# A change to a kernel

A Trainium2 kernel in Tile for eight cores. Each change is traced through the code before it is run; then its result is given, and at the end why.

## The inputs

From the reference program:

~~~python
D_MODEL = 1024
BATCH = 1
SEQ = 256
DEPTH = 1
GRID_W = 64
CTX_LEN = 256
W_CONV = 1024
CONV_K = 31
W_LRU = 1024
LRU_HEADS = 8
LRU_HEAD_DIM = W_LRU // LRU_HEADS
LRU_CONV_K = 4
LRU_C = 8.0
N_GROUPS = 4
EXPERTS_PER_GROUP = 4
N_EXPERTS = N_GROUPS * EXPERTS_PER_GROUP
TOP_K_IN_GROUP = 2
D_EXPERT = 512
EPS = 1e-6
SPLITS = (W_CONV, 2 * W_CONV, 2 * W_CONV + W_LRU, 2 * W_CONV + 2 * W_LRU, 2 * W_CONV + 2 * W_LRU + D_MODEL)
REC0 = 2 * W_CONV + W_LRU
REC1 = 2 * W_CONV + 2 * W_LRU
IN_COLS = 2 * W_CONV + 2 * W_LRU + 2 * D_MODEL
kernel_name = "hybrid_conformer_rglru_hmoe_prefix_block"
~~~

The reference program's inputs, by name, type and shape, before any split over the cores:

~~~text
x: bfloat16 [1, 256, 1024]
c: bfloat16 [1, 1024]
ctx: bfloat16 [1, 256, 1024]
c_ctx: bfloat16 [1024]
w_ada: bfloat16 [1, 1024, 6144]
b_ada: bfloat16 [1, 6144]
g_mix: bfloat16 [1, 1024]
w_in: bfloat16 [1, 1024, 6144]
b_in: bfloat16 [1, 6144]
conv_w: bfloat16 [1, 31, 1024]
conv_b: bfloat16 [1, 1024]
ln_g: bfloat16 [1, 1024]
ln_b: bfloat16 [1, 1024]
w_pa: bfloat16 [1, 1024, 1024]
lru_conv_w: bfloat16 [1, 4, 1024]
lru_conv_b: bfloat16 [1, 1024]
w_r_f: bfloat16 [1, 8, 128, 128]
b_r_f: bfloat16 [1, 8, 128]
w_i_f: bfloat16 [1, 8, 128, 128]
b_i_f: bfloat16 [1, 8, 128]
lam_f: bfloat16 [1, 1024]
w_r_b: bfloat16 [1, 8, 128, 128]
b_r_b: bfloat16 [1, 8, 128]
w_i_b: bfloat16 [1, 8, 128, 128]
b_i_b: bfloat16 [1, 8, 128]
lam_b: bfloat16 [1, 1024]
w_pb: bfloat16 [1, 1024, 1024]
w_o: bfloat16 [1, 1024, 1024]
g_ffn: bfloat16 [1, 1024]
w_grp: bfloat16 [1, 1024, 4]
b_grp: bfloat16 [1, 4]
w_er: bfloat16 [1, 1024, 16]
b_er: bfloat16 [1, 16]
w_gate: bfloat16 [1, 16, 1024, 512]
w_up: bfloat16 [1, 16, 1024, 512]
w_down: bfloat16 [1, 16, 512, 1024]
g_final: bfloat16 [1024]
~~~

## The kernel

This version passes the check below. Parts that the changes do not touch are left out, as marked.

~~~python
from concourse import mybir
import concourse.bass as bass
DT = mybir.dt
F32, F16, BF16 = DT.float32, DT.float16, DT.bfloat16
ACT = mybir.ActivationFunctionType
OP = mybir.AluOpType
AX = mybir.AxisListType
ALL = ("core_a", "core_b", "hbm")
G8 = [list(range(8))]
C = 96
EPS = 1e-6
def input_shard_spec():
    own = {
        "conv_w": (None, None, ALL),
        "conv_b": (None, ALL),
        "ln_g": (None, ALL),
        "ln_b": (None, ALL),
        "w_pa": (None, None, ALL),
        "lru_conv_w": (None, None, ALL),
        "lru_conv_b": (None, ALL),
        "lam_f": (None, ALL),
        "lam_b": (None, ALL),
# ... lines 23 to 35 left out
def kernel(tc, ins, outs):
    with tc.sbuf_pool(name="sb", bufs=1) as sb, tc.psum_pool(name="ps", bufs=8) as pp:
        with tc.manual_schedule():
            build(tc, ins, outs[0], sb, pp)
def build(tc, ins, out, sb, pp):
    nc = tc.nc
    V, S, T, PL = nc.vector, nc.scalar, nc.tensor, nc.gpsimd
    def t(shape, dt, name, tag=None):
        return sb.tile(shape, dt, name=name, tag=tag or name)
    def bank(name, shape=(128, 512), dt=F32):
        return pp.tile(list(shape), dt, name=name, tag="bank")
    def load(dst, src, after=None, q=nc.sync):
        d = q.dma_start(out=dst, in_=src)
        if after is not None:
            tc.add_manual_dep(d.ins, after.ins.name, mybir.DependencyInfo(mybir.DependencyClass.Sync, mybir.DependencyReason.DATA), reason="keeps the queues free for the exchange")
        return d
    cc_sb = t([128, 2, 8], BF16, "cc_sb")
    pr1 = t([56, 128], BF16, "pr1")
    prA = t([42, 128], BF16, "prA")
    prB = t([2, 128], BF16, "prB")
    prC = t([4, 128], BF16, "prC")
    xin = t([128, 4, 1024], BF16, "xin")
    dact = t([128, 4], F32, "dact")
    eps_t = t([128, 1], F32, "eps_t")
    wm = t([128, 512], F16, "wm")
    V.memset(eps_t[:], EPS)
    V.memset(wm[:], 0.0)
    load(cc_sb[:, 0, :], ins["c"][0].rearrange("(p k) -> p k", k=8))
    load(cc_sb[:, 1, :], ins["c_ctx"][:].rearrange("(p k) -> p k", k=8), q=S)
    S.activation(dact[:, 0:1], eps_t[:], ACT.Tanh)
    def load_x(b):
        load(xin[:, b, :], (ins["ctx"] if b < 2 else ins["x"])[0, (b % 2) * 128:(b % 2) * 128 + 128, :])
    load_x(0)
    load_x(1)
    load(pr1[0:48, :], ins["b_ada"][0].rearrange("(r c) -> r c", c=128), q=S)
    load(pr1[48:56, :], ins["g_mix"][0].rearrange("(r c) -> r c", c=128), q=S)
    load(prA[0:31, :], ins["conv_w"][0], q=S)
    pid = nc.partition_id()
    wada = ins["w_ada"][0].rearrange("(p k) c -> p k c", k=8)
    wa1 = t([128, 8, 256], BF16, "wa1")
    load(wa1[:], wada[:, :, bass.ds(pid * 256, 256)])
    load_x(2)
    load_x(3)
    win = ins["w_in"][0].rearrange("(k p) c -> p k c", p=128)
    w_in = [t([128, 8, 128], BF16, f"win{j}") for j in range(6)]
    wa2 = t([128, 8, 512], BF16, "wa2")
    pr3 = t([19, 128], BF16, "pr3")
    xo = t([128, 2, 128], BF16, "xo")
    wr16 = t([128, 20], BF16, "wr16")
# ... lines 85 to 90 left out
    def load_win(j, after=None):
        load(w_in[j][:], win[:, :, bass.ds(pid * 128 + j * 1024, 128)], after)
    def load_expert(n, e, after=None):
        w = {"w_gate": wgt, "w_up": wup, "w_down": wdn}[n][e]
        load(w[:], ins[n][0, e].rearrange("(k p) f -> p k f", p=128), after)
    a1r = t([128, 8, 4], F32, "a1r")
# ... lines 97 to 102 left out
    st5r = t([128, 8, 42], F32, "st5r")
    xs_all = t([128, 8, 256], F16, "xs_all")
    xres = t([128, 8, 32], F32, "xres")
# ... lines 106 to 109 left out
    o_b = t([128, 8, 256], BF16, "o_b")
    dsts = [a1r, a2r, lbr, st2r, y_all, s_all, m_all, st5r, xs_all, xres, r6, r6b, jr, o_a, o_b]
    with tc.collective(replica_groups=G8, shared_outs=[d[:] for d in dsts], sems=len(dsts)) as cc:
        sem = {id(d): s for d, s in zip(dsts, cc.sems)}
        def gather(dst, src, a2a=False, rows=(0, 128)):
            kw = dict(rearrange="R p S f -> S p R f") if a2a else dict(repeat="R p f -> S p R f")
            d = dst[rows[0]:rows[1]]
            inc = cc.remote_dma_broadcast_einops(d, src, remote_sem=sem[id(dst)], **kw)
            cc.wait_inc(sem[id(dst)], inc, acquire=[d])
        ones32 = t([128, 128], F32, "ones32")
        V.memset(ones32[:], 1.0)
        id32 = t([128, 128], F32, "id32")
        PL.memset(id32[:], 0.0)
        PL.affine_select(out=id32[:], in_=id32[:], compare_op=OP.not_equal, fill=1.0, base=0, pattern=[[-1, 128]], channel_multiplier=1)
        load(prB[0:1, :], ins["lam_f"][:], q=PL)
        load(prB[1:2, :], ins["lam_b"][:], q=PL)
        load(prA[31:35, :], ins["lru_conv_w"][0], q=PL)
        load(prA[36:42, :], ins["b_in"][0].rearrange("(j c) -> j c", j=6)[:, bass.ds(pid * 128, 128)], q=PL)
        load(prA[35:36, :], ins["lru_conv_b"][:], q=PL)
        for i, n in enumerate(("b_r_f", "b_i_f", "b_r_b", "b_i_b")):
            load(prC[i:i + 1, :], ins[n][0], q=PL)
        id16 = t([128, 128], F16, "id16")
        V.tensor_copy(id16[:], id32[:])
        idb = t([128, 128], BF16, "idb")
        V.tensor_copy(idb[:], id32[:])
        ones16 = t([128, 128], F16, "ones16")
        V.memset(ones16[:], 1.0)
        inv16 = t([128, 1], F16, "inv16")
        V.memset(inv16[:], 1.0 / 1024)
        quarter = t([128, 1], F32, "quarter")
        V.memset(quarter[:], 0.25)
        xrp = t([128, 2, 259], F16, "xrp")
        V.memset(xrp[:, :, 0:2], 0.0)
        V.memset(xrp[:, :, 258:259], 0.0)
        zp = t([128, 4, 94], F16, "zp")
        V.memset(zp[:, :, 0:15], 0.0)
        V.memset(zp[:, :, 79:94], 0.0)
        wbank = bank("wbank")
        def warm(n):
            for _ in range(n):
                T.matmul(wbank[:], wm[:, 0:128], wm[:], start=True, stop=True)
        cf = t([128, 2, 8], F32, "cf")
        V.tensor_scalar(cf[:], cc_sb[:], scalar1=0.5, scalar2=None, op0=OP.mult)
        cth = t([128, 2, 8], F32, "cth")
        S.activation(cth[:], cf[:], ACT.Tanh)
        sc16 = t([128, 8, 2], F16, "sc16")
        V.scalar_tensor_tensor(sc16[:].rearrange("p k v -> p v k"), cth[:], 1.0, cf[:], op0=OP.add, op1=OP.mult)
        ss = t([128, 5], F32, "ss")
        rs = t([128, 4], F32, "rs")
        rl = t([128, 4], F32, "rl")
        dr = t([128, 4, 128], F16, "dr")
        junk = t([128, 2, 1024], F16, "junk")
        def sq_act(b, lo, hi, col):
            S.activation(junk[:, 0, lo:hi], xin[:, b, lo:hi], ACT.Square, accum_out=ss[:, col:col + 1])
        def sq_dve(b, lo, hi, col):
            V.scalar_tensor_tensor(junk[:, 1, lo:hi], xin[:, b, lo:hi], 1.0, xin[:, b, lo:hi], op0=OP.mult, op1=OP.mult, accum_out=ss[:, col:col + 1])
        sq_act(0, 0, 1024, 0)
        sq_dve(1, 0, 1024, 1)
        warm(8)
        ptp = bank("ptp", (128, 1024), BF16)
        T.transpose(ptp[:, 0:2], prB[:], idb[0:2, 0:2])
        ptB = t([128, 2], F32, "ptB")
        V.tensor_copy(ptB[:], ptp[:, 0:2])
        lab = t([128, 2], F32, "lab")
        S.activation(lab[:], ptB[:], ACT.Abs)
        lex = t([128, 2], F32, "lex")
        S.activation(lex[:], lab[:], ACT.Exp, scale=-1.0)
        lmx = t([128, 2], F32, "lmx")
        V.tensor_scalar(lmx[:], ptB[:], scalar1=-1.0, scalar2=0.0, op0=OP.mult, op1=OP.max)
        S.activation(dact[:, 1:2], lex[:, 0:1], ACT.Sqrt)
        pa1 = bank("pa1")
        for b in range(2):
            for k in range(8):
                T.matmul(pa1[:, 2 * b:2 * b + 2], wa1[:, k, b * 128:b * 128 + 128], sc16[:, k, :], start=(k == 0), stop=(k == 7))
        a1s = t([128, 4], F32, "a1s")
        e1 = V.tensor_copy(a1s[:], pa1[:, 0:4])
        gather(a1r, a1s[:])
        for j in (3, 1, 0):
            load_win(j, e1)
        for i, n in enumerate(("w_r_f", "w_i_f", "w_r_b", "w_i_b")):
            load(wg_lru[:, i, :], ins[n][0, 0])
        load_win(2)
        load(pr3[0:8, :], ins["g_ffn"][0].rearrange("(r c) -> r c", c=128))
        load(pr3[8:16, :], ins["g_final"][:].rearrange("(r c) -> r c", c=128))
        load(pr3[16:17, :], ins["conv_b"][:])
        load(pr3[17:18, :], ins["ln_g"][:])
        load(pr3[18:19, :], ins["ln_b"][:])
        load_win(4)
        load_win(5)
        for n in ("w_pb", "w_pa", "w_o"):
            load(wp[n][:], ins[n][0].rearrange("(k p) c -> p k c", p=128))
        load(xo[:], ins["x"][0].rearrange("(b p) d -> p b d", p=128)[:, :, bass.ds(pid * 128, 128)])
        load(wr16[:, 0:4], ins["w_grp"][0])
        load(wr16[:, 4:20], ins["w_er"][0])
        load(br[:, 0:4], ins["b_grp"][:])
        load(br[:, 4:20], ins["b_er"][:])
        T.transpose(ptp[:, 128:184], pr1[:], idb[0:56, 0:56])
        T.transpose(ptp[:, 256:298], prA[:], idb[0:42, 0:42])
        S.activation(rl[:, 0:2], ss[:, 0:2], ACT.Sqrt, bias=eps_t[:], scale=1.0 / 1024)
        V.reciprocal(rs[:, 0:2], rl[:, 0:2])
        for b in range(2):
            V.tensor_scalar(dr[:, b, :], id16[:], scalar1=rs[:, b:b + 1], scalar2=None, op0=OP.mult)
        pt1 = t([128, 56], F32, "pt1")
        V.tensor_copy(pt1[:], ptp[:, 128:184])
        ptA = t([128, 42], F32, "ptA")
        V.tensor_copy(ptA[:], ptp[:, 256:298])
        sq_act(2, 0, 1024, 2)
        sq_dve(3, 0, 512, 3)
        sq_act(3, 512, 1024, 4)
        V.tensor_add(ss[:, 3:4], ss[:, 3:4], ss[:, 4:5])
        S.activation(rl[:, 2:4], ss[:, 2:4], ACT.Sqrt, bias=eps_t[:], scale=1.0 / 1024)
        V.reciprocal(rs[:, 2:4], rl[:, 2:4])
        for b in (2, 3):
            V.tensor_scalar(dr[:, b, :], id16[:], scalar1=rs[:, b:b + 1], scalar2=None, op0=OP.mult)
        ptAh = t([128, 42], F32, "ptAh")
        V.tensor_scalar(ptAh[:], ptA[:], scalar1=0.5, scalar2=None, op0=OP.mult)
        a1 = t([128, 16, 2], F32, "a1")
        V.tensor_add(a1[:], a1r[:].rearrange("p r (b v) -> p (r b) v", v=2), pt1[:, 0:16].unsqueeze(2).broadcast_to([128, 16, 2]))
        g1 = t([128, 8, 2], F32, "g1")
        V.scalar_tensor_tensor(g1[:], a1[:, 8:16, :], 1.0, pt1[:, 48:56].unsqueeze(2).broadcast_to([128, 8, 2]), op0=OP.add, op1=OP.mult)
        warm(3)
        hx = t([128, 8, 512], F16, "hx")
        for q in range(2):
            v = 1 - q
            lo = 256 * q
            for kk in range(4):
                tp = bank(f"tp{q}{kk}", (128, 2, 256))
                for k2 in range(2):
                    k = kk * 2 + k2
                    for b in range(2):
                        T.matmul(tp[:, k2, b * 128:b * 128 + 128], xin[:, 2 * q + b, k * 128:k * 128 + 128], dr[:, 2 * q + b, :], start=True, stop=True)
                for k in (kk * 2, kk * 2 + 1):
                    if kk % 2 == 0:
                        S.activation(hx[:, k, lo:lo + 256], tp[:, k % 2, :], ACT.Identity, bias=a1[:, k, v:v + 1], scale=g1[:, k, v:v + 1])
                    else:
                        V.tensor_scalar(hx[:, k, lo:lo + 256], tp[:, k % 2, :], scalar1=g1[:, k, v:v + 1], scalar2=a1[:, k, v:v + 1], op0=OP.mult, op1=OP.add)
            if q == 0:
                T.transpose(ptp[:, 384:388], prC[:], idb[0:4, 0:4])
        def pcol(i, half=False):
            return (ptAh if half else ptA)[:, i:i + 1]
        dg = t([128, 35, 128], BF16, "dg")
        for i in range(4):
            V.tensor_scalar(dg[:, 31 + i, :], idb[:], scalar1=pcol(31 + i), scalar2=None, op0=OP.mult)
        for lo_, hi_ in ((0, 8), (8, 16), (16, 24), (24, 31)):
            PL.tensor_tensor(out=dg[:, lo_:hi_, :], in0=idb[:].unsqueeze(1).broadcast_to([128, hi_ - lo_, 128]), in1=ptA[:, lo_:hi_].unsqueeze(2).broadcast_to([128, hi_ - lo_, 128]), op=OP.mult)
        ptCh = t([128, 4], F32, "ptCh")
        V.tensor_scalar(ptCh[:], ptp[:, 384:388], scalar1=0.5, scalar2=None, op0=OP.mult)
        lln = t([128, 2], F32, "lln")
        S.activation(lln[:], lex[:], ACT.Ln, bias=ones32[:, 0:1])
        S.activation(dact[:, 2:3], lln[:, 0:1], ACT.Tanh)
        def proj(j, lo, n, ps):
            for k in range(8):
                T.matmul(ps, w_in[j][:, k, :], hx[:, k, lo:lo + n], start=(k == 0), stop=(k == 7))
        pxr = bank("pxr")
        proj(3, 0, 256, pxr[:, 0:256])
        proj(3, 256, 256, pxr[:, 256:512])
        V.tensor_scalar(xrp[:, :, 2:258], pxr[:].rearrange("p (s n) -> p s n", s=2), scalar1=pcol(39), scalar2=None, op0=OP.add)
        pv = bank("pv")
        proj(1, 256, 256, pv[:, 0:256])
        thv = t([128, 256], F32, "thv")
        S.activation(thv[:], pv[:, 0:256], ACT.Tanh, bias=pcol(37, True), scale=0.5)
        pxc = bank("pxc")
        for i in range(4):
            T.matmul(pxc[:].rearrange("p (s n) -> p s n", s=2), dg[:, 31 + i, :], xrp[:, :, i:i + 256], start=(i == 0), stop=(i == 3))
        xc = t([128, 512], F16, "xc")
        V.tensor_scalar(xc[:], pxc[:], scalar1=pcol(35), scalar2=None, op0=OP.add)
        sp = t([128, 2], F32, "sp")
        V.tensor_add(sp[:], lmx[:], lln[:])
        m4 = t([128, 2], F32, "m4")
        V.tensor_scalar(m4[:], sp[:], scalar1=-4.0, scalar2=None, op0=OP.mult)
        pu = bank("pu")
        proj(0, 256, 256, pu[:, 0:256])
        th, a_, bx, e2, sq = {}, {}, {}, {}, {}
        def gate(i):
            pg = bank(f"pg{i}")
            T.matmul(pg[:], wg_lru[:, i, :], xc[:], start=True, stop=True)
            th[i] = t([128, 512], F32, f"th{i}")
            S.activation(th[i][:], pg[:], ACT.Tanh, bias=ptCh[:, i:i + 1], scale=0.5)
        def a_of(d):
            a_[d] = t([128, 512], F32, f"a{d}")
            S.activation(a_[d][:], th[2 * d][:], ACT.Exp, bias=m4[:, d:d + 1], scale=m4[:, d:d + 1])
        def e2_of(d):
            e2[d] = t([128, 512], F32, f"e2{d}")
            PL.tensor_mul(e2[d][:], a_[d][:], a_[d][:])
        def bx_of(d):
            bx[d] = t([128, 512], F32, f"bx{d}")
            V.scalar_tensor_tensor(bx[d][:], th[2 * d + 1][:], 1.0, xc[:], op0=OP.add, op1=OP.mult)
        uh = t([128, 256], F32, "uh")
        V.tensor_scalar(uh[:], pu[:, 0:256], scalar1=0.5, scalar2=pcol(36, True), op0=OP.mult, op1=OP.add)
        V.scalar_tensor_tensor(zp[:, :, 15:79], thv[:].rearrange("p (r n) -> p r n", r=4), 1.0, uh[:].rearrange("p (r n) -> p r n", r=4), op0=OP.add, op1=OP.mult)
        gate(0)
        a_of(0)
        e2_of(0)
        gate(1)
        py = bank("py")
        yg = t([128, 256], F32, "yg")
        y2 = t([128, 256], F32, "y2")
        y3 = t([128, 256], F32, "y3")
        gate(2)
        gate(3)
        proj(2, 256, 256, py[:, 0:256])
        V.tensor_scalar(yg[:], py[:, 0:256], scalar1=pcol(38), scalar2=None, op0=OP.add)
        bx_of(0)
        S.activation(y2[:], yg[:], ACT.Square)
        V.scalar_tensor_tensor(y3[:], y2[:], 1.0 / 0.044715, yg[:], op0=OP.add, op1=OP.mult)
        a_of(1)
        e2_of(1)
        thy = t([128, 256], F32, "thy")
        S.activation(thy[:], y3[:], ACT.Tanh, scale=0.7978845608028654 * 0.044715)
        S.activation(dact[:, 3:4], thy[:, 0:1], ACT.Sqrt, bias=eps_t[:], scale=0.0)
        bx_of(1)
        gy = t([128, 256], F32, "gy")
        V.scalar_tensor_tensor(gy[:], thy[:], 1.0, yg[:], op0=OP.add, op1=OP.mult)
        pz = bank("pz")
        for i in range(31):
            T.matmul(pz[:, 0:256].rearrange("p (r n) -> p r n", r=4), dg[:, i, :], zp[:, :, i:i + 64], start=(i == 0), stop=(i == 30))
        pp3 = bank("pp3", (128, 1024), BF16)
        T.transpose(pp3[:, 0:19], pr3[:], idb[0:19, 0:19])
        pt3 = t([128, 19], F32, "pt3")
        V.tensor_copy(pt3[:], pp3[:, 0:19])
        pt3h = t([128, 3], F32, "pt3h")
        V.tensor_scalar(pt3h[:], pt3[:, 16:19], scalar1=0.5, scalar2=None, op0=OP.mult)
        dlg = t([128, 128], F16, "dlg")
        V.tensor_scalar(dlg[:], id16[:], scalar1=pt3h[:, 1:2], scalar2=None, op0=OP.mult)
        zc = t([128, 256], F16, "zc")
        V.tensor_scalar(zc[:], pz[:, 0:256], scalar1=pt3[:, 16:17], scalar2=None, op0=OP.add)
        zq = t([128, 256], BF16, "zq")
        S.activation(zq[:], zc[:], ACT.Square)
        for d in range(2):
            sq[d] = e2[d]
            S.activation(sq[d][:], e2[d][:], ACT.Sqrt, bias=quarter[:], scale=-0.25)
        pst = bank("pst")
        for b in range(2):
            T.matmul(pst[:, b:b + 1], zc[:, b * 128:b * 128 + 128], inv16[:], start=True, stop=True)
        for b in range(2):
            T.matmul(pst[:, 2 + b:3 + b], zq[:, b * 128:b * 128 + 128], inv16[:], start=True, stop=True)
        st2 = t([128, 4], F32, "st2")
        e2i = V.tensor_copy(st2[:], pst[:, 0:4])
        gather(st2r, st2[:])
        load(wa2[:], wada[:, :, bass.ds(pid * 512 + 2048, 512)], e2i)
        PL.tensor_mul(bx[0][:], bx[0][:], sq[0][:])
        PL.tensor_mul(bx[1][:], bx[1][:], sq[1][:])
        h0, h1 = th[0], th[2]
        pgab = bank("pgab")
        proj(4, 256, 256, pgab[:, 0:256])
        proj(5, 256, 256, pgab[:, 256:512])
        pgr = bank("pgr")
        T.matmul(pgr[:, 0:128], ones16[:], dlg[:], start=True, stop=True)
        grow = t([128, 128], F16, "grow")
        S.activation(grow[:], pgr[:, 0:128], ACT.Identity)
        pa2 = bank("pa2")
        for b in range(4):
            for k in range(8):
                T.matmul(pa2[:, 2 * b:2 * b + 2], wa2[:, k, b * 128:b * 128 + 128], sc16[:, k, :], start=(k == 0), stop=(k == 7))
        warm(6)
        mom = t([128, 4], F32, "mom")
        V.tensor_reduce(mom[:], st2r[:].rearrange("p r c -> p c r"), axis=AX.X, op=OP.add)
        msq = t([128, 2], F32, "msq")
        V.tensor_mul(msq[:], mom[:, 0:2], mom[:, 0:2])
        var = t([128, 2], F32, "var")
        V.tensor_sub(var[:], mom[:, 2:4], msq[:])
        V.tensor_scalar(var[:], var[:], scalar1=0.0, scalar2=None, op0=OP.max)
        V.tensor_tensor_scan(h0[:], a_[0][:], bx[0][:], 0.0, op0=OP.mult, op1=OP.add)
        sd = t([128, 2], F32, "sd")
        S.activation(sd[:], var[:], ACT.Sqrt, bias=eps_t[:])
        S.activation(dact[:, 3:4], sd[:, 0:1], ACT.Tanh)
        tha = t([128, 256], F32, "tha")
        thb = t([128, 256], F32, "thb")
        S.activation(thb[:], pgab[:, 256:512], ACT.Tanh, bias=pcol(41, True), scale=0.5)
        S.activation(tha[:], pgab[:, 0:256], ACT.Tanh, bias=pcol(40, True), scale=0.5)
        ab = t([128, 4], F32, "ab")
        V.reciprocal(ab[:, 0:2], sd[:])
# ... lines 382 to 385 left out
        pab = bank("pab")
        T.matmul(pab[:], grow[:], dab[:].rearrange("p i n -> p (i n)"), start=True, stop=True)
        V.tensor_tensor_scan(h1[:, 0:256][:, ::-1], a_[1][:, 0:256][:, ::-1], bx[1][:, 0:256][:, ::-1], 0.0, op0=OP.mult, op1=OP.add)
        zl = t([128, 256], F32, "zl")
        V.tensor_mul(zl[:], zc[:], pab[:, 0:256])
        zh = t([128, 256], F32, "zh")
        V.scalar_tensor_tensor(zh[:], pab[:, 256:512], pt3h[:, 2:3], zl[:], op0=OP.add, op1=OP.add)
        V.tensor_tensor_scan(h1[:, 256:512][:, ::-1], a_[1][:, 256:512][:, ::-1], bx[1][:, 256:512][:, ::-1], h1[:, 0:1], op0=OP.mult, op1=OP.add)
        zt = t([128, 256], F32, "zt")
        S.activation(zt[:], zh[:], ACT.Tanh)
        s16 = t([128, 256], F16, "s16")
        e3 = V.scalar_tensor_tensor(s16[:], zt[:], 1.0, zh[:], op0=OP.add, op1=OP.mult)
        gather(s_all, s16[:])
        hs = t([128, 256], F32, "hs")
        V.tensor_add(hs[:], h0[:, 256:512], h1[:, 256:512])
        yb = t([128, 256], F16, "yb")
        e3 = V.scalar_tensor_tensor(yb[:], hs[:], 0.5, gy[:], op0=OP.mult, op1=OP.mult)
        gather(y_all, yb[:])
        a2s = t([128, 4], F32, "a2s")
        V.tensor_copy(a2s[:], pa2[:, 0:8].rearrange("p (b v) -> p b v", v=2)[:, :, 0])
        gather(a2r, a2s[:])
        load_expert("w_gate", 0, e3)
        S.activation(dact[:, 0:1], zt[:, 0:1], ACT.Sqrt, bias=eps_t[:], scale=0.0)
        pxo = bank("pxo", (128, 1024), BF16)
        for b in range(2):
            T.transpose(pxo[:, b * 128:b * 128 + 128], xo[:, b, :], idb[:])
        xt = t([128, 256], F32, "xt")
        V.tensor_copy(xt[:], pxo[:, 0:256])
# ... lines 414 to 416 left out
        V.tensor_scalar(br32[:], br[:], scalar1=0.125, scalar2=None, op0=OP.mult)
        pm = bank("pm")
        pmb = bank("pmb")
        warm(8)
        for k in range(8):
            T.matmul(pm[:, 0:256], wp["w_pa"][:, k, :], s_all[:, k, :], start=(k == 0), stop=(k == 7))
        for k in range(8):
            T.matmul(pmb[:, 0:256], wp["w_pb"][:, k, :], y_all[:, k, :], start=(k == 0), stop=(k == 7))
        ma = t([128, 256], F32, "ma", tag="y2")
        V.scalar_tensor_tensor(ma[:], tha[:], 1.0, pm[:, 0:256], op0=OP.add, op1=OP.mult)
        a2 = t([128, 32], F32, "a2")
        V.tensor_add(a2[:], a2r[:].rearrange("p r b -> p (r b)"), pt1[:, 16:48])
        ow = t([128, 3], F32, "ow")
        V.tensor_copy(ow[:, 2:3], a2[:, bass.ds(pid + 8, 1)])
        shb = t([128, 128], F32, "shb")
        V.tensor_scalar(shb[:], ones32[:], scalar1=ow[:, 2:3], scalar2=None, op0=OP.mult)
# ... lines 433 to 452 left out
        PL.affine_select(out=tri[:], in_=ones16[:], compare_op=OP.is_gt, fill=0.0, base=0, pattern=[[1, 128]], channel_multiplier=-1)
# ... lines 454 to 479 left out
        e5 = V.tensor_copy(st5[:], prt[:, 0:42])
        gather(st5r, st5[:])
        gather(xs_all, xsn[:])
        gather(xres, x2[:].rearrange("p (s n) -> p s n", s=8), a2a=True)
        load_expert("w_gate", 1, e5)
        load_expert("w_up", 1)
        load_expert("w_down", 0)
        load_expert("w_down", 1)
        lb = t([128, 20], F32, "lb")
        V.tensor_reduce(lb[:], lbr[:].rearrange("p r c -> p c r"), axis=AX.X, op=OP.add)
        lg = t([128, 2, 21], F32, "lg")
        V.tensor_reduce(lg[:].rearrange("p b c -> p (b c)"), st5r[:].rearrange("p r c -> p c r"), axis=AX.X, op=OP.add)
        r2l = t([128, 2], F32, "r2l")
        S.activation(r2l[:], lg[:, :, 20], ACT.Sqrt, bias=eps_t[:], scale=1.0 / 1024)
        S.activation(dact[:, 1:2], r2l[:, 0:1], ACT.Exp)
        r2 = t([128, 2], F32, "r2")
        V.reciprocal(r2[:], r2l[:])
        lo = t([128, 2, 20], F32, "lo")
        for b in range(2):
            V.scalar_tensor_tensor(lo[:, b, :], lg[:, b, 0:20], r2[:, b:b + 1], lb[:], op0=OP.mult, op1=OP.add)
        gm = t([128, 2], F32, "gm")
        V.tensor_reduce(gm[:], lo[:, :, 0:4], axis=AX.X, op=OP.max)
        gd = t([128, 2, 4], F32, "gd")
        V.tensor_sub(gd[:], lo[:, :, 0:4], gm[:].unsqueeze(2).broadcast_to([128, 2, 4]))
        pen = t([128, 2, 4], F32, "pen")
        V.tensor_scalar(pen[:], gd[:], scalar1=0.0, scalar2=-3e38, op0=OP.is_lt, op1=OP.mult)
        em = t([128, 2, 16], F32, "em")
        V.tensor_add(em[:].rearrange("p b (g e) -> p b g e", g=4), lo[:, :, 4:20].rearrange("p b (g e) -> p b g e", g=4), pen[:].unsqueeze(3).broadcast_to([128, 2, 4, 4]))
        top = t([128, 2, 8], F32, "top")
        for b in range(2):
            V.max(top[:, b, :], em[:, b, :])
        emo = em[:, :, bass.ds(pid * 2, 2)]
        ge = t([128, 2, 4], F32, "ge")
        S.activation(ge[:], gd[:], ACT.Exp)
        mo = t([128, 2, 2], F16, "mo")
        V.tensor_tensor(mo[:], emo, top[:, :, 1:2].broadcast_to([128, 2, 2]), op=OP.is_ge)
        warm(14)
        ppos = bank("ppos")
        T.matmul(ppos[:, 0:2], tri[:], mo[:, 0, :], start=True, stop=True)
        T.matmul(ppos[:, 2:4], tri[:], mo[:, 1, :], start=True, stop=False)
        T.matmul(ppos[:, 2:4], ones16[:], mo[:, 0, :], start=False, stop=True)
        posm = t([128, 2, 2], F32, "posm")
        V.scalar_tensor_tensor(posm[:], ppos[:, 0:4].rearrange("p (b e) -> p b e", b=2), 1.0, mo[:], op0=OP.add, op1=OP.mult)
        def gather_mat(p):
            pm_ = t([128, 2, 2 * C], F16, f"P{p}", tag="P")
            for b in range(2):
                for e in range(2):
                    V.tensor_scalar(pm_[:, b, e * C:e * C + C], iot[:, p * C:p * C + C], scalar1=posm[:, b, e:e + 1], scalar2=r2[:, b:b + 1], op0=OP.is_equal, op1=OP.mult)
            return pm_
        P0 = gather_mat(0)
        d12 = t([128, 2], F32, "d12")
        V.tensor_sub(d12[:], top[:, :, 1], top[:, :, 0])
        ed = t([128, 2], F32, "ed")
        S.activation(ed[:], d12[:], ACT.Exp)
        S.activation(dact[:, 0:1], ed[:, 0:1], ACT.Silu)
        def weights():
            gs = t([128, 2], F32, "gs")
            V.tensor_reduce(gs[:], ge[:], axis=AX.X, op=OP.add)
            den = t([128, 2], F32, "den")
            V.scalar_tensor_tensor(den[:], ed[:], 1.0, gs[:], op0=OP.add, op1=OP.mult)
            w1 = t([128, 2], F32, "w1")
            V.reciprocal(w1[:], den[:])
# ... lines 542 to 566 left out
        def scatter_mat(p):
            pc_ = t([128, 2, 2, C], F16, f"Pc{p}", tag="Pc")
            for b in range(2):
                for e in range(2):
                    V.tensor_scalar(pc_[:, b, e, :], iot[:, p * C:p * C + C], scalar1=posm[:, b, e:e + 1], scalar2=st["cb"][:, b, e:e + 1], op0=OP.is_equal, op1=OP.mult)
            return pc_
# ... lines 573 to 619 left out
        def write0(k, ps):
            if k % 4 < 2:
                V.tensor_scalar(acc[:, :, k, :], ps.rearrange("p (s n) -> p s n", s=8), scalar1=a2[:, 24 + k:25 + k], scalar2=None, op0=OP.mult)
            else:
                S.activation(acc[:, :, k, :], ps.rearrange("p (s n) -> p s n", s=8), ACT.Identity, scale=a2[:, 24 + k:25 + k])
# ... lines 625 to 635 left out
        with tc.If(most > C):
            accx = t([128, 8, 256], F32, "accx", tag="xin")
            accb = t([128, 8, 8, 32], F16, "accb", tag="wa1")
            def write1(k, ps):
                V.tensor_scalar(accx[:, k, :], ps, scalar1=a2[:, 24 + k:25 + k], scalar2=None, op0=OP.mult)
            def write2(k, ps):
                V.scalar_tensor_tensor(accb[:, :, k, :], ps.rearrange("p (s n) -> p s n", s=8), a2[:, 24 + k:25 + k], accx[:, k, :].rearrange("p (s n) -> p s n", s=8), op0=OP.mult, op1=OP.add)
            for p, wr in ((1, write1), (2, write2)):
                moe_back(p, moe_front(p, gather_mat(p)), scatter_mat(p), wr)
            gather(r6b, accb[:].rearrange("p s k n -> p s (k n)"), a2a=True)
            pfx = bank("pfx")
            for r in range(8):
                T.matmul(pfx[:, 0:256], id16[:], r6b[:, r, :], start=(r == 0), stop=(r == 7))
            V.tensor_add(xres[:].rearrange("p k n -> p (k n)"), pfx[:, 0:256], xres[:].rearrange("p k n -> p (k n)"))
        gather(jr, a1s[:])
        S.activation(dact[:, 2:3], eps_t[:], ACT.Sqrt)
        pf = bank("pf")
        for r in range(8):
            T.matmul(pf[:, 0:256], id16[:], r6[:, r, :], start=(r == 0), stop=(r == 7))
        xf = t([128, 8, 32], F32, "xf")
        V.tensor_add(xf[:].rearrange("p k n -> p (k n)"), pf[:, 0:256], xres[:].rearrange("p k n -> p (k n)"))
        xfq = t([128, 8, 32], F16, "xfq")
        S.activation(xfq[:], xf[:], ACT.Square, scale=1.0 / 32)
        xf16 = t([128, 8, 32], F16, "xf16")
        V.tensor_copy(xf16[:], xf[:])
        pss = bank("pss")
        for k in range(8):
            for q in range(4):
                T.matmul(pss[32 * q:32 * q + 32, 0:1], xfq[:, k, :], ones16[:, 0:1], start=(k == 0), stop=(k == 7))
        pyo = bank("pyo")
        for k in range(8):
            q = k // 2
            T.matmul(pyo[32 * q:32 * q + 32, (k % 2) * 128:(k % 2) * 128 + 128], xf16[:, k, :], gfd[:, k, :], start=True, stop=True)
        rfl = t([128, 1], F32, "rfl")
        S.activation(rfl[:], pss[:, 0:1], ACT.Sqrt, bias=eps_t[:])
        rf = t([128, 1], F32, "rf")
        V.reciprocal(rf[:], rfl[:])
# ... lines 673 to 681 left out
~~~

## The check

Each version is built for the chip and then run in the instruction-level simulator with its race detector on. The run must end, and the outputs must be finite and agree with the reference within bounds. A version can fail by a data race, a semaphore race, a deadlock, NaN or inf, wrong values, a read of memory that it has not written, or a refusal by the build. The simulator fills memory that was never written with NaN and refuses most reads of bytes that still belong to an earlier tile. Tile gives a tile its slot at its first write; tiles of one tag take their slots in the order in which the code first writes them, while other ready work may be reordered; a deadlock over slots is found when the kernel is built.

## Change 1, to the kernel above

~~~diff
--- before.py
+++ after.py
@@ -65,15 +65,16 @@
     S.activation(dact[:, 0:1], eps_t[:], ACT.Tanh)
     def load_x(b):
         load(xin[:, b, :], (ins["ctx"] if b < 2 else ins["x"])[0, (b % 2) * 128:(b % 2) * 128 + 128, :])
-    load_x(0)
-    load_x(1)
+    load(prB[0:1, :], ins["lam_f"][:], q=S)
+    load(prB[1:2, :], ins["lam_b"][:], q=S)
     load(pr1[0:48, :], ins["b_ada"][0].rearrange("(r c) -> r c", c=128), q=S)
     load(pr1[48:56, :], ins["g_mix"][0].rearrange("(r c) -> r c", c=128), q=S)
-    load(prA[0:31, :], ins["conv_w"][0], q=S)
+    load_x(0)
     pid = nc.partition_id()
     wada = ins["w_ada"][0].rearrange("(p k) c -> p k c", k=8)
     wa1 = t([128, 8, 256], BF16, "wa1")
     load(wa1[:], wada[:, :, bass.ds(pid * 256, 256)])
+    load_x(1)
     load_x(2)
     load_x(3)
     win = ins["w_in"][0].rearrange("(k p) c -> p k c", p=128)
@@ -121,8 +122,7 @@
         id32 = t([128, 128], F32, "id32")
         PL.memset(id32[:], 0.0)
         PL.affine_select(out=id32[:], in_=id32[:], compare_op=OP.not_equal, fill=1.0, base=0, pattern=[[-1, 128]], channel_multiplier=1)
-        load(prB[0:1, :], ins["lam_f"][:], q=PL)
-        load(prB[1:2, :], ins["lam_b"][:], q=PL)
+        load(prA[0:31, :], ins["conv_w"][0], q=PL)
         load(prA[31:35, :], ins["lru_conv_w"][0], q=PL)
         load(prA[36:42, :], ins["b_in"][0].rearrange("(j c) -> j c", j=6)[:, bass.ds(pid * 128, 128)], q=PL)
         load(prA[35:36, :], ins["lru_conv_b"][:], q=PL)
@@ -163,20 +163,21 @@
             S.activation(junk[:, 0, lo:hi], xin[:, b, lo:hi], ACT.Square, accum_out=ss[:, col:col + 1])
         def sq_dve(b, lo, hi, col):
             V.scalar_tensor_tensor(junk[:, 1, lo:hi], xin[:, b, lo:hi], 1.0, xin[:, b, lo:hi], op0=OP.mult, op1=OP.mult, accum_out=ss[:, col:col + 1])
-        sq_act(0, 0, 1024, 0)
-        sq_dve(1, 0, 1024, 1)
-        warm(8)
         ptp = bank("ptp", (128, 1024), BF16)
+        warm(4)
         T.transpose(ptp[:, 0:2], prB[:], idb[0:2, 0:2])
+        warm(6)
         ptB = t([128, 2], F32, "ptB")
         V.tensor_copy(ptB[:], ptp[:, 0:2])
+        sq_act(0, 0, 1024, 0)
         lab = t([128, 2], F32, "lab")
         S.activation(lab[:], ptB[:], ACT.Abs)
         lex = t([128, 2], F32, "lex")
         S.activation(lex[:], lab[:], ACT.Exp, scale=-1.0)
+        S.activation(dact[:, 1:2], lex[:, 0:1], ACT.Sqrt)
+        sq_act(1, 512, 1024, 4)
         lmx = t([128, 2], F32, "lmx")
         V.tensor_scalar(lmx[:], ptB[:], scalar1=-1.0, scalar2=0.0, op0=OP.mult, op1=OP.max)
-        S.activation(dact[:, 1:2], lex[:, 0:1], ACT.Sqrt)
         pa1 = bank("pa1")
         for b in range(2):
             for k in range(8):
@@ -204,30 +205,25 @@
         load(br[:, 0:4], ins["b_grp"][:])
         load(br[:, 4:20], ins["b_er"][:])
         T.transpose(ptp[:, 128:184], pr1[:], idb[0:56, 0:56])
-        T.transpose(ptp[:, 256:298], prA[:], idb[0:42, 0:42])
+        sq_dve(1, 0, 512, 1)
+        pt1 = t([128, 56], F32, "pt1")
+        V.tensor_copy(pt1[:], ptp[:, 128:184])
+        V.tensor_add(ss[:, 1:2], ss[:, 1:2], ss[:, 4:5])
         S.activation(rl[:, 0:2], ss[:, 0:2], ACT.Sqrt, bias=eps_t[:], scale=1.0 / 1024)
         V.reciprocal(rs[:, 0:2], rl[:, 0:2])
         for b in range(2):
             V.tensor_scalar(dr[:, b, :], id16[:], scalar1=rs[:, b:b + 1], scalar2=None, op0=OP.mult)
-        pt1 = t([128, 56], F32, "pt1")
-        V.tensor_copy(pt1[:], ptp[:, 128:184])
-        ptA = t([128, 42], F32, "ptA")
-        V.tensor_copy(ptA[:], ptp[:, 256:298])
         sq_act(2, 0, 1024, 2)
-        sq_dve(3, 0, 512, 3)
-        sq_act(3, 512, 1024, 4)
-        V.tensor_add(ss[:, 3:4], ss[:, 3:4], ss[:, 4:5])
+        a1 = t([128, 16, 2], F32, "a1")
+        V.tensor_add(a1[:], a1r[:].rearrange("p r (b v) -> p (r b) v", v=2), pt1[:, 0:16].unsqueeze(2).broadcast_to([128, 16, 2]))
+        g1 = t([128, 8, 2], F32, "g1")
+        V.scalar_tensor_tensor(g1[:], a1[:, 8:16, :], 1.0, pt1[:, 48:56].unsqueeze(2).broadcast_to([128, 8, 2]), op0=OP.add, op1=OP.mult)
+        sq_dve(3, 0, 1024, 3)
         S.activation(rl[:, 2:4], ss[:, 2:4], ACT.Sqrt, bias=eps_t[:], scale=1.0 / 1024)
         V.reciprocal(rs[:, 2:4], rl[:, 2:4])
         for b in (2, 3):
             V.tensor_scalar(dr[:, b, :], id16[:], scalar1=rs[:, b:b + 1], scalar2=None, op0=OP.mult)
-        ptAh = t([128, 42], F32, "ptAh")
-        V.tensor_scalar(ptAh[:], ptA[:], scalar1=0.5, scalar2=None, op0=OP.mult)
-        a1 = t([128, 16, 2], F32, "a1")
-        V.tensor_add(a1[:], a1r[:].rearrange("p r (b v) -> p (r b) v", v=2), pt1[:, 0:16].unsqueeze(2).broadcast_to([128, 16, 2]))
-        g1 = t([128, 8, 2], F32, "g1")
-        V.scalar_tensor_tensor(g1[:], a1[:, 8:16, :], 1.0, pt1[:, 48:56].unsqueeze(2).broadcast_to([128, 8, 2]), op0=OP.add, op1=OP.mult)
-        warm(3)
+        warm(2)
         hx = t([128, 8, 512], F16, "hx")
         for q in range(2):
             v = 1 - q
@@ -244,7 +240,13 @@
                     else:
                         V.tensor_scalar(hx[:, k, lo:lo + 256], tp[:, k % 2, :], scalar1=g1[:, k, v:v + 1], scalar2=a1[:, k, v:v + 1], op0=OP.mult, op1=OP.add)
             if q == 0:
-                T.transpose(ptp[:, 384:388], prC[:], idb[0:4, 0:4])
+                pts = bank("pts", (128, 1024), BF16)
+                T.transpose(pts[:, 0:42], prA[:], idb[0:42, 0:42])
+                T.transpose(pts[:, 128:132], prC[:], idb[0:4, 0:4])
+                ptA = t([128, 42], F32, "ptA")
+                V.tensor_copy(ptA[:], pts[:, 0:42])
+                ptAh = t([128, 42], F32, "ptAh")
+                V.tensor_scalar(ptAh[:], ptA[:], scalar1=0.5, scalar2=None, op0=OP.mult)
         def pcol(i, half=False):
             return (ptAh if half else ptA)[:, i:i + 1]
         dg = t([128, 35, 128], BF16, "dg")
@@ -253,26 +255,28 @@
         for lo_, hi_ in ((0, 8), (8, 16), (16, 24), (24, 31)):
             PL.tensor_tensor(out=dg[:, lo_:hi_, :], in0=idb[:].unsqueeze(1).broadcast_to([128, hi_ - lo_, 128]), in1=ptA[:, lo_:hi_].unsqueeze(2).broadcast_to([128, hi_ - lo_, 128]), op=OP.mult)
         ptCh = t([128, 4], F32, "ptCh")
-        V.tensor_scalar(ptCh[:], ptp[:, 384:388], scalar1=0.5, scalar2=None, op0=OP.mult)
+        V.tensor_scalar(ptCh[:], pts[:, 128:132], scalar1=0.5, scalar2=None, op0=OP.mult)
         lln = t([128, 2], F32, "lln")
         S.activation(lln[:], lex[:], ACT.Ln, bias=ones32[:, 0:1])
         S.activation(dact[:, 2:3], lln[:, 0:1], ACT.Tanh)
         def proj(j, lo, n, ps):
             for k in range(8):
                 T.matmul(ps, w_in[j][:, k, :], hx[:, k, lo:lo + n], start=(k == 0), stop=(k == 7))
-        pxr = bank("pxr")
-        proj(3, 0, 256, pxr[:, 0:256])
-        proj(3, 256, 256, pxr[:, 256:512])
-        V.tensor_scalar(xrp[:, :, 2:258], pxr[:].rearrange("p (s n) -> p s n", s=2), scalar1=pcol(39), scalar2=None, op0=OP.add)
+        pxr, pxc = [bank("pxr0"), bank("pxr1")], []
+        xc = t([128, 512], F16, "xc")
         pv = bank("pv")
-        proj(1, 256, 256, pv[:, 0:256])
         thv = t([128, 256], F32, "thv")
-        S.activation(thv[:], pv[:, 0:256], ACT.Tanh, bias=pcol(37, True), scale=0.5)
-        pxc = bank("pxc")
-        for i in range(4):
-            T.matmul(pxc[:].rearrange("p (s n) -> p s n", s=2), dg[:, 31 + i, :], xrp[:, :, i:i + 256], start=(i == 0), stop=(i == 3))
-        xc = t([128, 512], F16, "xc")
-        V.tensor_scalar(xc[:], pxc[:], scalar1=pcol(35), scalar2=None, op0=OP.add)
+        for h in range(2):
+            proj(3, 256 * h, 256, pxr[h][:, 0:256])
+            V.tensor_scalar(xrp[:, h, 2:258], pxr[h][:, 0:256], scalar1=pcol(39), scalar2=None, op0=OP.add)
+        for h in range(2):
+            pxc.append(bank(f"pxc{h}"))
+            for i in range(4):
+                T.matmul(pxc[h][:, 0:256], dg[:, 31 + i, :], xrp[:, h, i:i + 256], start=(i == 0), stop=(i == 3))
+            V.tensor_scalar(xc[:, 256 * h:256 * h + 256], pxc[h][:, 0:256], scalar1=pcol(35), scalar2=None, op0=OP.add)
+            if h == 0:
+                proj(1, 256, 256, pv[:, 0:256])
+                S.activation(thv[:], pv[:, 0:256], ACT.Tanh, bias=pcol(37, True), scale=0.5)
         sp = t([128, 2], F32, "sp")
         V.tensor_add(sp[:], lmx[:], lln[:])
         m4 = t([128, 2], F32, "m4")
@@ -306,38 +310,38 @@
         y2 = t([128, 256], F32, "y2")
         y3 = t([128, 256], F32, "y3")
         gate(2)
+        a_of(1)
+        e2_of(1)
         gate(3)
         proj(2, 256, 256, py[:, 0:256])
+        pp3 = bank("pp3", (128, 1024), BF16)
+        T.transpose(pp3[:, 0:19], pr3[:], idb[0:19, 0:19])
         V.tensor_scalar(yg[:], py[:, 0:256], scalar1=pcol(38), scalar2=None, op0=OP.add)
+        V.tensor_mul(y2[:], yg[:], yg[:])
+        V.scalar_tensor_tensor(y3[:], y2[:], 1.0 / 0.044715, yg[:], op0=OP.add, op1=OP.mult)
         bx_of(0)
-        S.activation(y2[:], yg[:], ACT.Square)
-        V.scalar_tensor_tensor(y3[:], y2[:], 1.0 / 0.044715, yg[:], op0=OP.add, op1=OP.mult)
-        a_of(1)
-        e2_of(1)
         thy = t([128, 256], F32, "thy")
         S.activation(thy[:], y3[:], ACT.Tanh, scale=0.7978845608028654 * 0.044715)
         S.activation(dact[:, 3:4], thy[:, 0:1], ACT.Sqrt, bias=eps_t[:], scale=0.0)
         bx_of(1)
-        gy = t([128, 256], F32, "gy")
-        V.scalar_tensor_tensor(gy[:], thy[:], 1.0, yg[:], op0=OP.add, op1=OP.mult)
-        pz = bank("pz")
-        for i in range(31):
-            T.matmul(pz[:, 0:256].rearrange("p (r n) -> p r n", r=4), dg[:, i, :], zp[:, :, i:i + 64], start=(i == 0), stop=(i == 30))
-        pp3 = bank("pp3", (128, 1024), BF16)
-        T.transpose(pp3[:, 0:19], pr3[:], idb[0:19, 0:19])
         pt3 = t([128, 19], F32, "pt3")
         V.tensor_copy(pt3[:], pp3[:, 0:19])
         pt3h = t([128, 3], F32, "pt3h")
         V.tensor_scalar(pt3h[:], pt3[:, 16:19], scalar1=0.5, scalar2=None, op0=OP.mult)
         dlg = t([128, 128], F16, "dlg")
         V.tensor_scalar(dlg[:], id16[:], scalar1=pt3h[:, 1:2], scalar2=None, op0=OP.mult)
+        gy = t([128, 256], F32, "gy")
+        V.scalar_tensor_tensor(gy[:], thy[:], 1.0, yg[:], op0=OP.add, op1=OP.mult)
+        pz = bank("pz")
+        for i in range(31):
+            T.matmul(pz[:, 0:256].rearrange("p (r n) -> p r n", r=4), dg[:, i, :], zp[:, :, i:i + 64], start=(i == 0), stop=(i == 30))
         zc = t([128, 256], F16, "zc")
         V.tensor_scalar(zc[:], pz[:, 0:256], scalar1=pt3[:, 16:17], scalar2=None, op0=OP.add)
         zq = t([128, 256], BF16, "zq")
-        S.activation(zq[:], zc[:], ACT.Square)
         for d in range(2):
             sq[d] = e2[d]
             S.activation(sq[d][:], e2[d][:], ACT.Sqrt, bias=quarter[:], scale=-0.25)
+        S.activation(zq[:], zc[:], ACT.Square)
         pst = bank("pst")
         for b in range(2):
             T.matmul(pst[:, b:b + 1], zc[:, b * 128:b * 128 + 128], inv16[:], start=True, stop=True)
@@ -350,18 +354,15 @@
         PL.tensor_mul(bx[0][:], bx[0][:], sq[0][:])
         PL.tensor_mul(bx[1][:], bx[1][:], sq[1][:])
         h0, h1 = th[0], th[2]
-        pgab = bank("pgab")
-        proj(4, 256, 256, pgab[:, 0:256])
-        proj(5, 256, 256, pgab[:, 256:512])
         pgr = bank("pgr")
         T.matmul(pgr[:, 0:128], ones16[:], dlg[:], start=True, stop=True)
         grow = t([128, 128], F16, "grow")
         S.activation(grow[:], pgr[:, 0:128], ACT.Identity)
-        pa2 = bank("pa2")
-        for b in range(4):
-            for k in range(8):
-                T.matmul(pa2[:, 2 * b:2 * b + 2], wa2[:, k, b * 128:b * 128 + 128], sc16[:, k, :], start=(k == 0), stop=(k == 7))
-        warm(6)
+        warm(2)
+        pgab = bank("pgab")
+        proj(4, 256, 256, pgab[:, 0:256])
+        proj(5, 256, 256, pgab[:, 256:512])
+        V.tensor_tensor_scan(h0[:], a_[0][:], bx[0][:], 0.0, op0=OP.mult, op1=OP.add)
         mom = t([128, 4], F32, "mom")
         V.tensor_reduce(mom[:], st2r[:].rearrange("p r c -> p c r"), axis=AX.X, op=OP.add)
         msq = t([128, 2], F32, "msq")
@@ -369,7 +370,6 @@
         var = t([128, 2], F32, "var")
         V.tensor_sub(var[:], mom[:, 2:4], msq[:])
         V.tensor_scalar(var[:], var[:], scalar1=0.0, scalar2=None, op0=OP.max)
-        V.tensor_tensor_scan(h0[:], a_[0][:], bx[0][:], 0.0, op0=OP.mult, op1=OP.add)
         sd = t([128, 2], F32, "sd")
         S.activation(sd[:], var[:], ACT.Sqrt, bias=eps_t[:])
         S.activation(dact[:, 3:4], sd[:, 0:1], ACT.Tanh)
@@ -386,6 +386,11 @@
         pab = bank("pab")
         T.matmul(pab[:], grow[:], dab[:].rearrange("p i n -> p (i n)"), start=True, stop=True)
         V.tensor_tensor_scan(h1[:, 0:256][:, ::-1], a_[1][:, 0:256][:, ::-1], bx[1][:, 0:256][:, ::-1], 0.0, op0=OP.mult, op1=OP.add)
+        pa2 = bank("pa2")
+        for b in range(4):
+            for k in range(8):
+                T.matmul(pa2[:, 2 * b:2 * b + 2], wa2[:, k, b * 128:b * 128 + 128], sc16[:, k, :], start=(k == 0), stop=(k == 7))
+        warm(4)
         zl = t([128, 256], F32, "zl")
         V.tensor_mul(zl[:], zc[:], pab[:, 0:256])
         zh = t([128, 256], F32, "zh")
@@ -417,7 +422,7 @@
         V.tensor_scalar(br32[:], br[:], scalar1=0.125, scalar2=None, op0=OP.mult)
         pm = bank("pm")
         pmb = bank("pmb")
-        warm(8)
+        warm(6)
         for k in range(8):
             T.matmul(pm[:, 0:256], wp["w_pa"][:, k, :], s_all[:, k, :], start=(k == 0), stop=(k == 7))
         for k in range(8):
@@ -488,10 +493,13 @@
         lb = t([128, 20], F32, "lb")
         V.tensor_reduce(lb[:], lbr[:].rearrange("p r c -> p c r"), axis=AX.X, op=OP.add)
         lg = t([128, 2, 21], F32, "lg")
-        V.tensor_reduce(lg[:].rearrange("p b c -> p (b c)"), st5r[:].rearrange("p r c -> p c r"), axis=AX.X, op=OP.add)
+        lgr = st5r[:].rearrange("p r (b c) -> p b c r", b=2)
+        V.tensor_reduce(lg[:, :, 20:21], lgr[:, :, 20:21, :], axis=AX.X, op=OP.add)
         r2l = t([128, 2], F32, "r2l")
         S.activation(r2l[:], lg[:, :, 20], ACT.Sqrt, bias=eps_t[:], scale=1.0 / 1024)
         S.activation(dact[:, 1:2], r2l[:, 0:1], ACT.Exp)
+        for b in range(2):
+            V.tensor_reduce(lg[:, b, 0:20], lgr[:, b, 0:20, :], axis=AX.X, op=OP.add)
         r2 = t([128, 2], F32, "r2")
         V.reciprocal(r2[:], r2l[:])
         lo = t([128, 2, 20], F32, "lo")
@@ -499,21 +507,22 @@
             V.scalar_tensor_tensor(lo[:, b, :], lg[:, b, 0:20], r2[:, b:b + 1], lb[:], op0=OP.mult, op1=OP.add)
         gm = t([128, 2], F32, "gm")
         V.tensor_reduce(gm[:], lo[:, :, 0:4], axis=AX.X, op=OP.max)
+        lgrp = lo[:, :, bass.ds(pid // 2 * 4 + 4, 4)]
+        lown = lo[:, :, bass.ds(pid * 2 + 4, 2)]
+        ahead = t([128, 2, 2, 4], F32, "ahead")
+        for e in range(2):
+            V.tensor_tensor(ahead[:, :, e, :], lgrp, lown[:, :, e:e + 1].broadcast_to([128, 2, 4]), op=OP.is_gt)
+        isg = t([128, 2, 1], F32, "isg")
+        V.tensor_tensor(isg[:], lo[:, :, bass.ds(pid // 2, 1)], gm[:].unsqueeze(2), op=OP.is_ge)
+        cnt_ = t([128, 2, 2], F32, "cnt_")
+        V.tensor_reduce(cnt_[:], ahead[:], axis=AX.X, op=OP.add)
+        mo = t([128, 2, 2], F16, "mo")
+        V.scalar_tensor_tensor(mo[:], cnt_[:], 1.5, isg[:].broadcast_to([128, 2, 2]), op0=OP.is_lt, op1=OP.mult)
         gd = t([128, 2, 4], F32, "gd")
         V.tensor_sub(gd[:], lo[:, :, 0:4], gm[:].unsqueeze(2).broadcast_to([128, 2, 4]))
-        pen = t([128, 2, 4], F32, "pen")
-        V.tensor_scalar(pen[:], gd[:], scalar1=0.0, scalar2=-3e38, op0=OP.is_lt, op1=OP.mult)
-        em = t([128, 2, 16], F32, "em")
-        V.tensor_add(em[:].rearrange("p b (g e) -> p b g e", g=4), lo[:, :, 4:20].rearrange("p b (g e) -> p b g e", g=4), pen[:].unsqueeze(3).broadcast_to([128, 2, 4, 4]))
-        top = t([128, 2, 8], F32, "top")
-        for b in range(2):
-            V.max(top[:, b, :], em[:, b, :])
-        emo = em[:, :, bass.ds(pid * 2, 2)]
         ge = t([128, 2, 4], F32, "ge")
         S.activation(ge[:], gd[:], ACT.Exp)
-        mo = t([128, 2, 2], F16, "mo")
-        V.tensor_tensor(mo[:], emo, top[:, :, 1:2].broadcast_to([128, 2, 2]), op=OP.is_ge)
-        warm(14)
+        warm(8)
         ppos = bank("ppos")
         T.matmul(ppos[:, 0:2], tri[:], mo[:, 0, :], start=True, stop=True)
         T.matmul(ppos[:, 2:4], tri[:], mo[:, 1, :], start=True, stop=False)
@@ -527,6 +536,14 @@
                     V.tensor_scalar(pm_[:, b, e * C:e * C + C], iot[:, p * C:p * C + C], scalar1=posm[:, b, e:e + 1], scalar2=r2[:, b:b + 1], op0=OP.is_equal, op1=OP.mult)
             return pm_
         P0 = gather_mat(0)
+        pen = t([128, 2, 4], F32, "pen")
+        V.tensor_scalar(pen[:], gd[:], scalar1=0.0, scalar2=-3e38, op0=OP.is_lt, op1=OP.mult)
+        em = t([128, 2, 16], F32, "em")
+        V.tensor_add(em[:].rearrange("p b (g e) -> p b g e", g=4), lo[:, :, 4:20].rearrange("p b (g e) -> p b g e", g=4), pen[:].unsqueeze(3).broadcast_to([128, 2, 4, 4]))
+        top = t([128, 2, 8], F32, "top")
+        for b in range(2):
+            V.max(top[:, b, :], em[:, b, :])
+        emo = em[:, :, bass.ds(pid * 2, 2)]
         d12 = t([128, 2], F32, "d12")
         V.tensor_sub(d12[:], top[:, :, 1], top[:, :, 0])
         ed = t([128, 2], F32, "ed")
@@ -652,16 +669,13 @@
         pf = bank("pf")
         for r in range(8):
             T.matmul(pf[:, 0:256], id16[:], r6[:, r, :], start=(r == 0), stop=(r == 7))
-        xf = t([128, 8, 32], F32, "xf")
-        V.tensor_add(xf[:].rearrange("p k n -> p (k n)"), pf[:, 0:256], xres[:].rearrange("p k n -> p (k n)"))
-        xfq = t([128, 8, 32], F16, "xfq")
-        S.activation(xfq[:], xf[:], ACT.Square, scale=1.0 / 32)
         xf16 = t([128, 8, 32], F16, "xf16")
-        V.tensor_copy(xf16[:], xf[:])
+        V.tensor_add(xf16[:].rearrange("p k n -> p (k n)"), pf[:, 0:256], xres[:].rearrange("p k n -> p (k n)"))
+        xfq = t([128, 8, 32], BF16, "xfq")
+        S.activation(xfq[:], xf16[:], ACT.Square, scale=1.0 / 32)
         pss = bank("pss")
         for k in range(8):
-            for q in range(4):
-                T.matmul(pss[32 * q:32 * q + 32, 0:1], xfq[:, k, :], ones16[:, 0:1], start=(k == 0), stop=(k == 7))
+            T.matmul(pss[:, 0:1], xfq[:, k, :].unsqueeze(1).broadcast_to([128, 4, 32]), ones16[:, 0:1], start=(k == 0), stop=(k == 7))
         pyo = bank("pyo")
         for k in range(8):
             q = k // 2
~~~

### Trace

1. The diff, hunk by hunk.
 - Loads: `prB` rows move to the S queue, `prA[0:31]` to the PL queue; `load_x(0)` goes after `pr1`, `load_x(1)` after `wa1`.
 - Start: `warm(8)` becomes 4+6; the squares of block 1 split into columns 1 and 4 of `ss`; `sq_dve(3)` takes the whole row; `a1`, `g1` move up.
 - `prA`, `prC` transposes go to a new bank `pts`; `ptA`, `ptAh` follow it.
 - `pxr` and `pxc` become two banks each, `xc` is written in halves.
 - `a_of(1)`, `e2_of(1)`, `pp3`, `pt3`, `dlg` move up; `y2` moves from S to V; `zq` follows the two Sqrt.
 - The `h0` scan moves before `mom`; `pgab` after `pgr`; `pa2` after `pab`; warm counts change.
 - The reduction of `st5r` splits through `lgr`; `mo` now comes from `ahead`, `isg`, `cnt_`; `pen`, `em`, `top`, `emo` move after `P0`.
 - Tail: `xf` goes, `xf16` is added directly, `xfq` becomes BF16, `pss` uses a broadcast stationary operand.

2. Are the moved loads complete before their readers? `prA` has 42 rows: 0:31, 31:35, 35:36 and 36:42, all now on PL, together all 42. `prB` rows 0 and 1 are both loaded. `pr1` 0:48 and 48:56 are unchanged. Each tile is allocated before its load, and Tile tracks each write for the transpose that reads it. All four `load_x` calls still exist. No byte lacks a writer.

3. Do the `ss` columns add up? `sq_act(0, 0, 1024, 0)` fills column 0. `sq_act(1, 512, 1024, 4)` fills column 4 and `sq_dve(1, 0, 512, 1)` column 1; `V.tensor_add(ss[:, 1:2], ss[:, 1:2], ss[:, 4:5])` joins them before the Sqrt of 0:2. `sq_act(2, ...)` fills column 2, `sq_dve(3, 0, 1024, 3)` column 3, before the Sqrt of 2:4. ACT writes `junk[:, 0]` and DVE `junk[:, 1]`, so the scratch does not cross engines.

4. Can the early read of `a1r` close a cycle across cores? V reaches the `a1` addition after `pt1`, the first `rs` and `dr`. The source `a1s` is copied earlier on V, from `pa1`, which needs `sc16` and `wa1` only. Each core sends before it waits, so no send sits behind a wait for itself. `sq_dve(3)` is merely later.

5. Bank slots at the start, eight in all. First writes: `wbank` (through `warm(4)`), `ptp`, `pa1`, `tp00` to `tp03`, then `pts`: exactly eight. `tp10` is the ninth. Its slot can come from `pa1`, freed after the `a1s` copy, or from `ptp`, whose last reader is now the `pt1` copy; both precede it in V's order and need no later PE work. `pts` itself lives until `ptCh`, which V reaches after the `hx` evacuations, `ptA`, `ptAh` and four `dg` columns. None of these needs a matmul after q=1.

6. Bank slots in the projections: with `wbank`, `pts`, `tp10` to `tp13`, `pxr0`, `pxr1` there are eight at most. `pxc0` needs one back: the `tp1x` banks are released by `hx` evacuations already required by `proj(3, 256, ...)`. Order then is `pxc0`, `pv`, `pxc1`, `pu`, `pg0` onward. Every release is an S or V operation on finished matmuls. `pv` is created before `pxc0` but gets its slot at its first write, so creation order is harmless.

7. Convolution by halves: trip h=0, i=0 reads `xrp[:, 0, 0:256]`; h=1, i=3 reads `xrp[:, 1, 3:259]`, and the row has 259 columns. Borders 0:2 and 258:259 are zeroed, 2:258 is written by the half's addition. Each group starts at i=0 and stops at i=3 in its own bank, so no start flag clears the other's bits. `xc` gets 0:256 and 256:512 before `gate(0)`.

8. Does the `pts` bank conflict between PE and V? Both transposes come first, then `V.tensor_copy(ptA[:], pts[:, 0:42])`. Outputs are BF16, from column 0 and 128, lengths 42 and 4. The Trainium skill's PSUM page says a 2-byte transpose writes aligned pairs; both lengths are even and both starts word-aligned. Intact.

9. Gates: `a_of(1)` reads `th[2]`, written by `gate(2)` just before, and `m4`. `bx_of(0)` needs `th[1]`, `bx_of(1)` needs `th[3]`; both gates precede. `pp3` is held until `pt3`, on V after `bx_of(1)`; that waits only on S work on `pg3`, issued earlier. `pz` comes later but live banks are then about `wbank`, `pp3`, `pz`. `zq` after the Sqrt reads the same `zc`. The `h0` scan overwrites `th[0]`, whose reader `a_of(0)` precedes it, and reads `bx[0]` after the PL multiply.

10. `pa2` after `pab`: `pab` waits for the `st2r` exchange, sent before. `wa2` is loaded after `e2i`, also before. `a2s` still reads `pa2` after its write. Banks live: `wbank`, `pgab`, `pab`, `pa2`, with `pgr` released by `grow`.

11. The split reduction: `lgr` is [128, 2, 21, 8]. Column 20 gives [128, 2, 1]; columns 0:20 per b give [128, 20]. All 42 of `lg` are written before `lo`.

12. Is the new selection the same? For pid 0: group slice 4:8, own 4:6. For pid 3: group 8:12, own 10:12. For pid 7: group 16:20, own 18:20, the end of 20. `ahead` counts experts of the group strictly greater; `cnt_` below 1.5 means first or second. `isg` compares column `pid // 2` with `gm`, a maximum over the same values, so equality is exact. This gives the old top-two mask except at exact ties. `mo` stays F16 [128, 2, 2]. `emo` and `top` still exist before `weights`, partly left out. The lowering of `pid // 2` is not printed; nothing shown forbids it.

13. Tail: `xfq[:, k, :].unsqueeze(1).broadcast_to([128, 4, 32])` has 4 × 32 = 128 stationary columns, step 0 then 1, partitions from dim 0. Output partition 32q+j gets the sum for column j, as the four quadrant matmuls gave. Is it legal? Stationary patterns are step and count pairs; the Trainium skill's SBUF page describes later dims as element steps, and the output is `pss[:, 0:1]`. BF16 against F16 already appears with `zq` and `inv16`. Squares in BF16 keep about three digits each, averaged over 1024 terms. Whether the left-out last lines name `xf` is unseen; `pyo` uses `xf16`.

14. Weighing: no ordering, slot, bounds or value fault follows from the printed lines. The riskiest new access is the zero-step stationary operand of `pss`, closed by its 128-column shape matching the 128 output partitions; next is `pid // 2`, closed for bounds by 16+4=20. The version should pass.

Verdict before the run: it passes the check (chance of passing: 79 in 100).

### Result

The version was refused by the build.

~~~text
AssertionError: matmul: the stationary operand (lhsT) lowers to [[256, 128], [0, 4], [1, 32]], which must be a [K, M] pattern with exactly one free dimension (got 3 dims including the partition dim); slice or rearrange lhsT so its free dims merge (the compiler back end: "RHS AP can only have one free dimension")
~~~

## Trying a fix

The message refuses a matmul whose lhsT lowers to [[256, 128], [0, 4], [1, 32]]. In `xfq` of [128, 8, 32] a partition row has 8 × 32 = 256 elements, the first pair. `xfq[:, k, :].unsqueeze(1).broadcast_to([128, 4, 32])`, which the change put into the `pss` matmul, gives the other two. Stepping 4 times by 0 and then 32 times by 1 is no single step, so they cannot merge into the one free dimension required, though 4 × 32 = 128 is the right count. One repair is to supply the four copies as 128 adjacent columns. Storing them when `S.activation` writes `xfq` keeps one matmul per `k`; bringing back the four quadrant matmuls would undo that. No other printed stationary operand repeats a dimension; the `dg` operands are plain slices.

~~~diff
--- before.py
+++ after.py
@@ -672,9 +672,9 @@
         xf16 = t([128, 8, 32], F16, "xf16")
         V.tensor_add(xf16[:].rearrange("p k n -> p (k n)"), pf[:, 0:256], xres[:].rearrange("p k n -> p (k n)"))
-        xfq = t([128, 8, 32], BF16, "xfq")
-        S.activation(xfq[:], xf16[:], ACT.Square, scale=1.0 / 32)
+        xfq = t([128, 8, 4, 32], BF16, "xfq")
+        S.activation(xfq[:], xf16[:].unsqueeze(2).broadcast_to([128, 8, 4, 32]), ACT.Square, scale=1.0 / 32)
         pss = bank("pss")
         for k in range(8):
-            T.matmul(pss[:, 0:1], xfq[:, k, :].unsqueeze(1).broadcast_to([128, 4, 32]), ones16[:, 0:1], start=(k == 0), stop=(k == 7))
+            T.matmul(pss[:, 0:1], xfq[:, k, :, :].rearrange("p q n -> p (q n)"), ones16[:, 0:1], start=(k == 0), stop=(k == 7))
         pyo = bank("pyo")
         for k in range(8):
~~~

Each `xfq[:, k, :, :]` is now 128 adjacent elements, so the stationary operand lowers to one free dimension, and column 32q+j still holds the square for j. The activation reads a partition and three free dimensions, like the additions for `em`. `xfq` grows from 512 to 2048 bytes per partition, while `xf` gave up 1024. The left-out last lines may still name `xf`, and slots and races have not yet been tested; those risks remain but look small. Chance of passing: 82 in 100.

The patched version passed the check.

The run confirms that 128 adjacent columns satisfy the builder, and that nothing else in the change fails this check; the patched version was not run on a chip. The fear that the left-out last lines name `xf`, a guess, did not come true. The patch cures the fault for the check and keeps one matmul per `k`. It gives up the compact `xfq`: 2048 bytes per partition instead of 512. Bringing back the older loop over `q` would have been another repair.

## Why change 1 failed

The deciding rule comes from the matmul builder's message, which quotes the compiler back end for it: the stationary operand must be a [K, M] pattern with exactly one free dimension. Two free dimensions with counts above 1, here 4 and 32, fold only where the outer step equals the inner count times the inner step, here 32, and a broadcast's is 0. Before the change the operand was the plain slice `xfq[:, k, :]`, and the four copies came from the loop `for q in range(4)` over output partitions `32 * q:32 * q + 32`.

On a chip. The build refuses this version, so no program exists and nothing reaches a chip.

The trace in hindsight. Step 13 reached the right line, asked "Is it legal?" and answered with "Stationary patterns are step and count pairs". That let the SBUF page's general description of an operand stand in for the narrower limit on a matmul's stationary operand. Step 14 repeated it: the operand was "closed by its 128-column shape matching the 128 output partitions". The element count was checked, the number of free dimensions was not; writing out the pattern would have shown it. In the printed code, each other matmul has a plain slice or a whole two-dimensional tile as its second argument, while three-dimensional views appear only as the third argument or the output, as in `zp[:, :, i:i + 64]`; that contrast was a warning, not proof.

Step 5's count includes both `ptp` and `pts`, eight banks in all, and stands. Step 12 left the lowering of `pid // 2` open; the patched version keeps it and passes.

To carry over. When a change puts a broadcast or rearranged view into the stationary operand of a matmul, write out its lowered step and count pairs and check that the free dimensions merge into one; a matching element count is not enough.
